# A change to a kernel

A Trainium2 kernel in raw Bass for eight cores. Each change is traced through the code before it is run; then its result is given, and at the end why.

## The inputs

From the reference program:

~~~python
D_MODEL = 1024
BATCH = 4
SEQ = 8192
DEPTH = 4
N_MIXERS = 2
EPS = 1e-6
CHUNK = 128
A_WIDTH = 2 * D_MODEL
A_GROUPS = 8
A_GROUP_DIM = A_WIDTH // A_GROUPS
B_WINDOWS = (2, 4, 8, 16)
B_GROUPS = len(B_WINDOWS)
B_WIDTH = D_MODEL
B_GROUP_DIM = B_WIDTH // B_GROUPS
D_FF = ((8 * D_MODEL + 3 * 256 - 1) // (3 * 256)) * 256
N_A_LAYERS = (DEPTH + 1) // 2
N_B_LAYERS = DEPTH // 2
kernel_name = 'hybrid_gmlp_pool_swiglu_trunk'
def setup_inputs(seed: int = 0) -> dict:
    key = jax.random.key(seed)
    ks = jax.random.split(key, 20)
    f32 = jnp.float32
    d = D_MODEL
    x = jax.random.normal(ks[0], (BATCH, SEQ, d), f32)
    a_w_in = jax.random.normal(ks[1], (N_A_LAYERS, d, 2 * A_WIDTH), f32) * d ** -0.5
    a_ln_g = 1.0 + 0.02 * jax.random.normal(ks[2], (N_A_LAYERS, A_WIDTH), f32)
    a_ln_b = 0.02 * jax.random.normal(ks[3], (N_A_LAYERS, A_WIDTH), f32)
    a_w_s = jnp.tril(jax.random.normal(ks[4], (N_A_LAYERS, A_GROUPS, CHUNK, CHUNK), f32) * CHUNK ** -0.5)
    a_b_s = 1.0 + 0.1 * jax.random.normal(ks[5], (N_A_LAYERS, A_GROUPS, CHUNK), f32)
    a_w_out = jax.random.normal(ks[6], (N_A_LAYERS, A_WIDTH, d), f32) * A_WIDTH ** -0.5
    b_w_in = jax.random.normal(ks[7], (N_B_LAYERS, d, B_WIDTH), f32) * d ** -0.5
    b_w_grp = jax.random.normal(ks[8], (N_B_LAYERS, B_GROUPS, B_GROUP_DIM, B_GROUP_DIM), f32) * B_GROUP_DIM ** -0.5
    b_scale = 1.0 + 0.1 * jax.random.normal(ks[9], (N_B_LAYERS, B_WIDTH), f32)
    b_w_out = jax.random.normal(ks[10], (N_B_LAYERS, B_WIDTH, d), f32) * B_WIDTH ** -0.5
    mix_pre_g = 1.0 + 0.02 * jax.random.normal(ks[11], (DEPTH, d), f32)
    mix_post_g = 1.0 + 0.02 * jax.random.normal(ks[12], (DEPTH, d), f32)
    ffn_pre_g = 1.0 + 0.02 * jax.random.normal(ks[13], (DEPTH, d), f32)
    ffn_post_g = 1.0 + 0.02 * jax.random.normal(ks[14], (DEPTH, d), f32)
    ffn_w_gate = jax.random.normal(ks[15], (DEPTH, d, D_FF), f32) * d ** -0.5
    ffn_w_up = jax.random.normal(ks[16], (DEPTH, d, D_FF), f32) * d ** -0.5
    ffn_w_down = jax.random.normal(ks[17], (DEPTH, D_FF, d), f32) * D_FF ** -0.5
    return {'x': x, 'a_w_in': a_w_in, 'a_ln_g': a_ln_g, 'a_ln_b': a_ln_b,
            'a_w_s': a_w_s, 'a_b_s': a_b_s, 'a_w_out': a_w_out,
            'b_w_in': b_w_in, 'b_w_grp': b_w_grp, 'b_scale': b_scale, 'b_w_out': b_w_out,
            'mix_pre_g': mix_pre_g, 'mix_post_g': mix_post_g,
            'ffn_pre_g': ffn_pre_g, 'ffn_post_g': ffn_post_g,
            'ffn_w_gate': ffn_w_gate, 'ffn_w_up': ffn_w_up, 'ffn_w_down': ffn_w_down}
~~~

## The kernel

This version passes the check below. Parts that the changes do not touch are left out, as marked.

~~~python
import numpy as np
import concourse.bass as bass
import concourse.mybir as mybir
from concourse.bass_utils import run_bass_kernel_spmd
F32 = mybir.dt.float32
BF16 = mybir.dt.bfloat16
I32 = mybir.dt.int32
AF = mybir.ActivationFunctionType
ALU = mybir.AluOpType
AX = mybir.AxisListType
NCORES = 8
D = 1024
KC = 8
T = 512
NCHUNK = 33
SKIP = 31
DFF = 2816
NJ = DFF // 128
NJP = NJ // 2
EPS = 1e-6
MAGIC = float(0x5F3759DF)
GC_LNG, GC_LNB, GC_BSC, GC_N = 0, 32, 64, 80
BASE = 16512
PIECE = 8192
W_BYTES = 135168
DN_OFF = NJP * PIECE
class Op:
    __slots__ = ("eng", "fn", "deps", "sig", "sigidx", "dsem", "dval", "pos", "gidx", "clk", "ckey")
    def __init__(self, eng, fn, dsem=None, dval=0):
        self.eng = eng
        self.fn = fn
# ... lines 32 to 34 left out
        self.dsem = dsem
        self.dval = dval
class Sched:
    ENGS = ("pe", "act", "dve", "pool", "sp")
    def __init__(self):
        self.ops = {e: [] for e in self.ENGS}
        self.res = {}
        self.dma_count = {}
        self.eclk = {e: {} for e in self.ENGS}
        self.gcount = 0
    def add(self, eng, fn, reads=(), writes=(), dsem=None, after=()):
        if dsem is not None:
            self.dma_count[dsem] = self.dma_count.get(dsem, 0) + 16
            op = Op(eng, fn, dsem, self.dma_count[dsem])
            op.ckey = ("dma", id(dsem))
            op.pos = op.dval
        else:
            op = Op(eng, fn)
            op.ckey = eng
            op.pos = len(self.ops[eng]) + 1
        self.gcount += 1
        op.gidx = self.gcount
        deps = {id(d): d for d in after}
        res = self.res
        for k in reads:
            rec = res.get(k)
            if rec is not None and rec[0] is not None:
                deps[id(rec[0])] = rec[0]
        for k in writes:
            rec = res.get(k)
            if rec is not None:
                if rec[0] is not None:
                    deps[id(rec[0])] = rec[0]
                for r in rec[1].values():
                    deps[id(r)] = r
        cand = []
        for d in deps.values():
            if d is op:
                continue
            if d.dsem is None and op.dsem is None and d.eng == eng and eng == "pe":
                continue
            cand.append(d)
        ek = self.eclk[eng]
        cand.sort(key=lambda d: -d.gidx)
        for d in cand:
            if ek.get(d.ckey, 0) >= d.pos:
                continue
            op.deps.append(d)
            for k, v in d.clk.items():
                if ek.get(k, 0) < v:
                    ek[k] = v
        clk = dict(ek)
        clk[op.ckey] = op.pos
        op.clk = clk
        rkey = op.ckey if op.dsem is None else (op.ckey, op.pos)
        for k in reads:
            rec = res.get(k)
            if rec is None:
                res[k] = [None, {rkey: op}]
            else:
                rec[1][rkey] = op
        for k in writes:
            res[k] = [op, {}]
        self.ops[eng].append(op)
        return op
    def emit(self, nc, engsem):
        for e in self.ENGS:
            for op in self.ops[e]:
                for d in op.deps:
                    if d.dsem is None:
                        d.sig = True
        for e in self.ENGS:
            n = 0
            for op in self.ops[e]:
                if op.dsem is None and op.sig:
                    n += 1
                    op.sigidx = n
        ops = self.ops
        def run(eng_name, eng):
            seen = {}
            for op in ops[eng_name]:
                need = {}
                for d in op.deps:
                    if d.dsem is not None:
                        sem, val = d.dsem, d.dval
                    else:
                        sem, val = engsem[d.eng], d.sigidx
                    k = id(sem)
                    if k not in need or need[k][1] < val:
                        need[k] = (sem, val)
                for k, (sem, val) in need.items():
                    if seen.get(k, 0) < val:
                        eng.wait_ge(sem, val)
                        seen[k] = val
                inst = op.fn(eng)
                if op.dsem is not None:
                    inst.then_inc(op.dsem, 16)
                elif op.sig:
                    inst.then_inc(engsem[eng_name], 1)
        with nc.Block() as block:
            @block.tensor
            def _(e):
                run("pe", e)
            @block.scalar
            def _(e):
                run("act", e)
            @block.vector
            def _(e):
                run("dve", e)
            @block.gpsimd
            def _(e):
                run("pool", e)
            @block.sync
            def _(e):
                run("sp", e)
                for sem, cnt in self.dma_count.items():
                    e.wait_ge(sem, cnt)
def split_chunks(n):
    sizes = {0: [4] * (n // 4), 1: [4] * (n // 4 - 2) + [3] * 3, 2: [4] * (n // 4 - 1) + [3] * 2,
# ... lines 154 to 160 left out
class Tile_:
    def __init__(self, pidx, kind, layer, i, chunks, last):
        self.pidx, self.kind, self.layer, self.i = pidx, kind, layer, i
        self.chunks, self.last = chunks, last
        self.n = len(chunks) * 128
def build_nc():
    nc = bass.Bass("TRN2", target_bir_lowering=False)
    S = Sched()
    def dram(name, shape, dt=F32, kind="ExternalInput"):
        return nc.dram_tensor(name, list(shape), dt, kind=kind).ap()
    x_in = dram("x_in", [NCHUNK, 128, D])
    y_out = dram("y_out", [NCHUNK, 128, D], kind="ExternalOutput")
    xs = nc.dram_tensor("xs", [NCHUNK, 128, D], F32).ap()
    hs = nc.dram_tensor("hs", [NCHUNK, 128, D], BF16).ap()
# ... lines 175 to 183 left out
    gvec_d = dram("gvec", [128, GC_N])
# ... lines 185 to 189 left out
    KG = 256
# ... lines 191 to 196 left out
        def v(self, c0=0, n=None):
            if n is None:
                n = self.cols - c0
            return self.t[:, c0:c0 + n]
        def k(self, c0=0, n=None):
            if n is None:
                n = self.cols - c0
            lo = self.off + c0 * self.esz
            hi = lo + n * self.esz
            return tuple(range(lo // KG, (hi + KG - 1) // KG))
    o = W_BYTES
    NXR, NHB, NST = 4, 2, 8
    XR = [Buf("XR%d" % i, o + i * 4096, 1024, F32) for i in range(NXR)]
    o += NXR * 4096
    HB = [Buf("HB%d" % i, o + i * 2048, 1024, BF16) for i in range(NHB)]
    o += NHB * 2048
    TMP = Buf("TMP", o, 1024, F32)
    MSA = [Buf("MSA%d" % i, o + i * 2048, 512, F32) for i in range(2)]
    o += 4096
    GPRE = Buf("GPRE", o, 1024, F32)
    o += 4096
    GPOST = Buf("GPOST", o, 1024, F32)
    o += 4096
    H = [Buf("H%d" % i, o + i * 8192, 4096, BF16) for i in range(2)]
    o += 16384
    GREG = o
    G = Buf("G", GREG, NJ * T, BF16)
    SG = Buf("SG", GREG + 24576, 512, F32)
    XP = [Buf("XP%d" % i, GREG + i * 4096, 1024, F32) for i in range(2)]
    U = Buf("U", GREG + 8192, 16 * T, BF16)
    BSB = Buf("BSB", GREG + 12288, 1024, F32)
    MSA.append(Buf("MSA2", GREG + 24576, 512, F32))
    PL = [Buf("PL%d" % i, GREG + i * 8192, 4096, BF16) for i in range(2)]
    NP = 5
    P = [Buf("P%d" % i, GREG + 16384 + i * 2048, 1024, BF16) for i in range(NP)]
    o += 26624
    ONE = Buf("ONE", o, 128, BF16)
    o += 256
    IDN = Buf("IDN", o, 128, BF16)
    o += 256
    GV = Buf("GV", o, GC_N, F32)
    o += 512
    LN = Buf("LN", o, 64, F32)
    o += 256
    ST = [Buf("ST%d" % i, o + i * 64, 16, F32) for i in range(NST)]
    o += NST * 64
    assert BASE + o <= 229344, o
    GU = [Buf("GU%d" % i, i * PIECE, 4096, BF16) for i in range(NJP)]
    DN = Buf("DN", DN_OFF, NJ * D, BF16)
    WV = [Buf("WV%d" % i, 16384 + i * PIECE, 4096, BF16) for i in range(4)]
    WU = [Buf("WU%d" % i, 49152 + i * PIECE, 4096, BF16) for i in range(4)]
    WO = Buf("WO", 81920, 16 * D, BF16)
    BIAS = Buf("BIAS", 0, 2048, F32)
    WSM = Buf("WSM", 8192, 1024, BF16)
    WSA = [Buf("WSA%d" % i, b, 1024, F32) for i, b in enumerate((114688 + 3 * 4096, 10240))]
    GP0 = Buf("GP0", 10240, 1024, F32)
    MASK = Buf("MASK", 14336, 128, F32)
    V = [Buf("V%d" % i, 114688 + i * 4096, 2048, BF16) for i in range(4)]
    JV = Buf("JV", 131072, 2048, BF16)
    WGF = Buf("WGF", 0, 2048, F32)
    WGT = Buf("WGT", 8192, 2048, BF16)
    WBO = Buf("WBO", 12288, KC * D, BF16)
    PM = Buf("PM", 49152, 3 * 512, BF16)
    WBI = Buf("WBI", 57344, KC * D, BF16)
    W2 = Buf("W2", 73728, KC * D, BF16)
    ps = nc.alloc_psum_tensor("ps", [128, 4096], F32)
    engsem = {e: nc.alloc_semaphore("sem_" + e) for e in ("pe", "act", "dve", "pool")}
    sems = {}
    def sem(name):
        if name not in sems:
            sems[name] = nc.alloc_semaphore("s_" + name)
        return sems[name]
    def dma(q, name, out, in_, reads, writes, after=()):
        S.add(q, lambda e: e.dma_start(out=out, in_=in_), reads, writes, dsem=sem(name), after=after)
    def mm(out, lhsT, rhs, start, stop, reads, writes):
        return S.add("pe", lambda e: e.matmul(out, lhsT=lhsT, rhs=rhs, start=start, stop=stop), reads, writes)
    def act(out, in_, func, reads, writes, scale=None, accum=None):
        kw = {}
        if scale is not None:
            kw["scale"] = scale
        if accum is not None:
            kw["accum_out"] = accum
        return S.add("act", lambda e: e.activation(out=out, in_=in_, func=func, **kw), reads, writes)
    def dve(fn, reads, writes):
        return S.add("dve", fn, reads, writes)
    def kb(b, n=1):
        return tuple(("ps", b + i) for i in range(n))
    def bank(b, n=512):
        return ps[:, b * 512:b * 512 + n]
    rot = {"b": 0, "st": 0, "hb": 0}
    def single():
        b = rot["b"]
        rot["b"] = (b + 1) % 8
        return b
    def pair():
        if rot["b"] % 2:
            rot["b"] = (rot["b"] + 1) % 8
        b = rot["b"]
        rot["b"] = (b + 2) % 8
        return b
    def stat():
        rot["st"] = (rot["st"] + 1) % NST
        return rot["st"]
    def hbuf():
        rot["hb"] = (rot["hb"] + 1) % NHB
        return rot["hb"]
    passes = [("A", 0), ("F", 0), ("B", 1), ("F", 1), ("A", 2), ("F", 2), ("B", 3), ("F", 3)]
    npass = len(passes)
    tiles = []
    for pidx, (kind, layer) in enumerate(passes):
        cs = split_chunks(NCHUNK)
        for i, c in enumerate(cs):
            tiles.append(Tile_(pidx, kind, layer, i, c, i == len(cs) - 1))
    for i, t in enumerate(tiles):
        t.idx = i
        t.h = H[i % 2]
    first = tiles[0]
    pre_list = [(t, c) for t in tiles for c in t.chunks if t.pidx == 0]
    post_list = [(t, c) for t in tiles for c in t.chunks]
    def gain_row(pidx, post):
        kind, layer = passes[pidx][0], passes[pidx][1]
        return (8 if kind == "F" else 0) + (4 if post else 0) + layer
    def load_gain(buf, name, r):
        dma("sp", name, buf.v(), gains[r].partition_broadcast(128), (), buf.k())
    cnt = {"xp": len(first.chunks), "xr": 0, "pre": 0, "post": 0}
    def xp_load():
        q = cnt["xp"]
        if q >= len(pre_list):
            return
        cnt["xp"] = q + 1
        b = XP[q % 2]
        dma("sp", "xp%d" % (q % 2), b.v(), x_in[pre_list[q][1]], (), b.k())
    def xr_load():
        q = cnt["xr"]
        if q >= len(post_list):
            return
        cnt["xr"] = q + 1
        t, c = post_list[q]
        b = XR[q % NXR]
        if t.pidx == 0:
            dma("sp", "xr%d" % (q % NXR), b.v(), x_in[c], (), b.k())
        else:
            dma("sp", "xr%d" % (q % NXR), b.v(), xs[c], (("xs", c),), b.k())
    def rstd(s, w):
        b, ks = ST[s], (("st", s),)
        x, y, c = b.v(2, w), b.v(4, w), b.v(6, w)
        dve(lambda e: e.tensor_scalar(out=x, in0=b.v(0, w), scalar1=EPS * 256.0, scalar2=None, op0=ALU.add), ks, ks)
        dve(lambda e: e.tensor_scalar(out=y.bitcast(I32), in0=x.bitcast(I32), scalar1=-0.5, scalar2=MAGIC,
                                      op0=ALU.mult, op1=ALU.add), ks, ks)
        for a in (3.0, 12.0):
            if w == 1:
                dve(lambda e: e.scalar_tensor_tensor(out=c, in0=y, scalar=y, in1=x, op0=ALU.mult, op1=ALU.mult),
                    ks, ks)
            else:
                dve(lambda e: e.tensor_tensor(out=c, in0=y, in1=y, op=ALU.mult), ks, ks)
                dve(lambda e: e.tensor_tensor(out=c, in0=c, in1=x, op=ALU.mult), ks, ks)
            dve(lambda e, a=a: e.scalar_tensor_tensor(out=y, in0=c, scalar=a, in1=y, op0=ALU.subtract,
                                                      op1=ALU.mult, reverse0=True), ks, ks)
    def square(src, keys, junk, s, col):
        act(junk.v(), src, AF.Square, keys, junk.k() + (("st", s),), scale=0.5, accum=ST[s].v(col, 1))
    def normed(xb, gain, hb, s, col):
        r = ST[s].v(4 + col, 1)
        dve(lambda e: e.scalar_tensor_tensor(out=hb.v(), in0=xb.v(), scalar=r, in1=gain.v(), op0=ALU.mult,
                                             op1=ALU.mult), xb.k() + gain.k() + (("st", s),), hb.k())
    def hcols(t, ci):
        o_ = t.h.v().rearrange("p (k t) -> p k t", k=KC)[:, :, ci * 128:(ci + 1) * 128]
        return o_, tuple(x for k in range(KC) for x in t.h.k(k * T + ci * 128, 128))
    def pre0():
        q = cnt["pre"]
        if q >= len(pre_list):
            return None
        cnt["pre"] = q + 1
        t, c = pre_list[q]
        ci = t.chunks.index(c)
        xb = XR[q] if t is first else XP[q % 2]
        hb = HB[hbuf()]
        s = stat()
        square(xb.v(), xb.k(), hb, s, 0)
        rstd(s, 1)
        normed(xb, GP0, hb, s, 0)
        o_, keys = hcols(t, ci)
        if t is first:
            b = single()
            pb = bank(b).bitcast(BF16)
            for k in range(KC):
                p_, i_ = pb[:, k * 128:(k + 1) * 128], hb.v(k * 128, 128)
                S.add("pe", lambda e, p_=p_, i_=i_: e.transpose(p_, i_, IDN.v()), hb.k(k * 128, 128) + IDN.k(), kb(b))
            return act(o_, pb.rearrange("p (k t) -> p k t", k=KC), AF.Copy, kb(b), keys)
        S.add("sp", lambda e: e.dma_start_transpose(out=o_, in_=hb.v()), hb.k(), keys,
              dsem=sem("tr%d_%d" % (t.idx % 2, ci)))
        xp_load()
    hq = []
    def hload(i):
        if i < len(tiles) and tiles[i].pidx > 0:
            for ci in range(len(tiles[i].chunks)):
                hq.append((tiles[i], ci))
    def hstep():
        if not hq:
            return
        t, ci = hq.pop(0)
        o_, keys = hcols(t, ci)
        in_ = hs[t.chunks[ci]]
        S.add("sp", lambda e: e.dma_start_transpose(out=o_, in_=in_), (("hs", t.chunks[ci]),), keys,
              dsem=sem("hl%d_%d" % (t.idx % 2, ci)))
    def hall(t):
        while hq and hq[0][0] is t:
            hstep()
    pending = []
    def finish(s, col, hb, i):
        q, t, c = pending.pop(0)
        xb = XR[q % NXR]
        if t.pidx < npass - 1:
            normed(xb, GPRE, hb, s, col)
            dma("sp", "hs%d" % i, hs[c], hb.v(), hb.k(), (("hs", c),))
        xr_load()
        if q + 1 < len(post_list) and post_list[q + 1][0].pidx != t.pidx and t.pidx + 2 < npass:
            load_gain(GPRE, "gpre", gain_row(t.pidx + 2, False))
    def flush():
        if not pending:
            return
        q, t, c = pending[0]
        s, i = stat(), hbuf()
        if t.pidx < npass - 1:
            square(XR[q % NXR].v(), XR[q % NXR].k(), HB[i], s, 0)
            rstd(s, 1)
        finish(s, 0, HB[i], i)
    def post(b):
        q = cnt["post"]
        cnt["post"] = q + 1
        t, c = post_list[q]
        xb, s, i = XR[q % NXR], stat(), hbuf()
        pv = bank(b, 1024)
        two = bool(pending) and pending[0][1].pidx < npass - 1
        square(pv, kb(b, 2), HB[i], s, 0)
        if two:
            o_ = XR[pending[0][0] % NXR]
            square(o_.v(), o_.k(), HB[i], s, 1)
        rstd(s, 2 if two else 1)
        r = ST[s].v(4, 1)
        dve(lambda e: e.scalar_tensor_tensor(out=TMP.v(), in0=pv, scalar=r, in1=GPOST.v(), op0=ALU.mult,
                                             op1=ALU.mult), kb(b, 2) + GPOST.k() + (("st", s),), TMP.k())
        dve(lambda e: e.tensor_tensor(out=xb.v(), in0=TMP.v(), in1=xb.v(), op=ALU.add), TMP.k() + xb.k(), xb.k())
        if t.pidx == npass - 1:
            dma("sp", "st%d" % (q % NXR), y_out[c], xb.v(), xb.k(), ())
        else:
            dma("sp", "st%d" % (q % NXR), xs[c], xb.v(), xb.k(), (("xs", c),))
        if pending:
            finish(s, 1, HB[i], i)
        if q + 1 < len(post_list) and post_list[q + 1][0].pidx != t.pidx:
            load_gain(GPOST, "gpost", gain_row(t.pidx + 1, True))
        pending.append((q, t, c))
        hstep()
    deferred = []
    todo = []
    def wload(name, buf, c0, n, ap, after=()):
        dma("pool", name, buf.v(c0, n), ap, (), buf.k(c0, n), after)
    def ld_gu(l, jp, after=()):
        wload("gu%d" % jp, GU[jp], 0, 4096, w_gu[l, jp], after)
    def ld_dn(l, q, after=()):
        n = min(4096, NJ * D - q * 4096)
        wload("dn%d" % q, DN, q * 4096, n, w_dn[l][:, q * 4096:q * 4096 + n], after)
    def ld_v(j, q, after=()):
        wload("av%d" % q, WV[q], 0, 4096, w_av[j, q], after)
    def ld_u(j, q, after=()):
        wload("au%d" % q, WU[q], 0, 4096, w_au[j, q], after)
    def ld_o(j, q, after=()):
        wload("ao%d" % q, WO, q * 4096, 4096, w_ao[j][:, q * 4096:(q + 1) * 4096], after)
    def ld_bi(j, q):
        wload("bi%d" % q, WBI, q * 4096, 4096, w_bi[j][:, q * 4096:(q + 1) * 4096])
    def ld_bo(j, q):
        wload("bo%d" % q, WBO, q * 4096, 4096, w_bo[j][:, q * 4096:(q + 1) * 4096])
    def ld_b(j, jp):
        if jp == 0:
            dma("sp", "wgf", WGF.v(), w_bg[j], (), WGF.k())
        elif jp in (4, 5):
            ld_bo(j, jp - 4)
        elif jp == 7:
            wload("pm", PM, 0, 1536, pm_d)
        elif jp in (8, 9):
            ld_bi(j, jp - 8)
    def ld_ws(j):
        dma("sp", "ws", WSA[j].v(), wsT_d[j], (), WSA[j].k())
        dma("sp", "mask", MASK.v(), maskT_d, (), MASK.k())
    def ld_bs(j):
        dma("sp", "bs", BSB.v(), bs_d[j].partition_broadcast(128), (), BSB.k())
    def next_pass(t):
        return passes[t.pidx + 1] if t.pidx + 1 < npass else None
    last = {"pe": None}
    def project(lhs, lkeys, nk, rhs, rkeys):
        b = pair()
        for k in range(nk):
            for hf in range(2):
                last["pe"] = mm(bank(b + hf), lhs(k), rhs(k, hf), k == 0, k == nk - 1, lkeys(k) + rkeys(k, hf), kb(b + hf))
        return b
    def run_deferred():
        if deferred:
            deferred.pop(0)()
    def run_todo(op):
        if todo:
            todo.pop(0)([op])
    def tile_f(t):
        l, n, h = t.layer, t.n, t.h
        np_ = next_pass(t) if t.last else None
        order = list(range(NJ))
        if t.i == 0 and passes[t.pidx - 1][0] == "B":
            order = [8, 9, 10, 11, 16, 17, 14, 15, 12, 13] + list(range(0, 8)) + list(range(18, NJ))
        elif t.i == 0:
            order = list(range(4, 8)) + list(range(0, 4)) + list(range(8, NJ))
        hall(t)
        for jn, j in enumerate(order):
            jp, jj = divmod(j, 2)
            b = pair()
            for hf in range(2):
                for k in range(KC):
                    c0 = hf * 2048 + k * 256 + jj * 128
                    pe = mm(bank(b + hf, n), GU[jp].v(c0, 128), h.v(k * T, n), k == 0, k == KC - 1,
                            GU[jp].k(c0, 128) + h.k(k * T, n), kb(b + hf))
            act(SG.v(0, n), bank(b, n), AF.Silu, kb(b), SG.k(0, n))
            o_, a_, s_ = G.v(j * T, n), bank(b + 1, n), SG.v(0, n)
            dve(lambda e, o_=o_, a_=a_, s_=s_: e.tensor_tensor(out=o_, in0=a_, in1=s_, op=ALU.mult),
                kb(b + 1) + SG.k(0, n), G.k(j * T, n))
            if np_ is not None and jj == 1:
                if np_[0] == "A":
                    if jp == 1:
                        ld_ws(np_[1] // 2)
                    elif 2 <= jp < 6:
                        ld_v(np_[1] // 2, jp - 2)
                else:
                    ld_b(np_[1] // 2, jp)
            if jn == 2 and not deferred:
                flush()
            if jn % 2 == 1:
                run_todo(pe)
                run_deferred()
        hload(t.idx + 2)
        for ci in range(len(t.chunks)):
            b = project(lambda k: G.v(k * T + ci * 128, 128), lambda k: G.k(k * T + ci * 128, 128), NJ,
                        lambda k, hf: DN.v(k * D + hf * 512, 512), lambda k, hf: DN.k(k * D + hf * 512, 512))
            if np_ is not None and np_[0] == "A" and ci < 3:
                ld_u(np_[1] // 2, ci, [last["pe"]])
            post(b)
        if np_ is not None and np_[0] == "A":
            ld_bs(np_[1] // 2)
    def setup_ws(j):
        dve(lambda e: e.tensor_tensor(
            out=WSM.v().rearrange("p (g t) -> p g t", g=8), in0=WSA[j].v().rearrange("p (g t) -> p g t", g=8),
            in1=MASK.v().unsqueeze(1).broadcast_to([128, 8, 128]), op=ALU.mult), WSA[j].k() + MASK.k(), WSM.k())
    def setup_bias(j):
        b = pair()
        for hf in range(2):
            mm(bank(b + hf), ONE.v(), WSM.v(hf * 512, 512), True, True, ONE.k() + WSM.k(hf * 512, 512), kb(b + hf))
        for fc in range(16):
            g = fc // 2
            dve(lambda e, fc=fc, g=g: e.scalar_tensor_tensor(
                out=BIAS.v(fc * 128, 128), in0=ps[:, b * 512 + g * 128:b * 512 + (g + 1) * 128],
                scalar=GV.v(GC_LNB + j * 16 + fc, 1), in1=BSB.v(g * 128, 128), op0=ALU.mult, op1=ALU.add),
                kb(b, 2) + GV.k() + BSB.k(g * 128, 128), BIAS.k(fc * 128, 128))
    def ln_v(lo, hi):
        n = hi - lo
        kr = tuple(("ln", i) for ci in range(lo, hi) for i in (4 * ci, 4 * ci + 1, 4 * ci + 2, 4 * ci + 3, 16 + ci))
        ks = tuple(("lnc", ci) for ci in range(lo, hi))
        def c(i):
            return LN.v(i + lo, n)
        def op(fn, reads=()):
            dve(fn, ks + reads, ks)
        op(lambda e: e.tensor_reduce(out=c(20), in_=LN.v(4 * lo, 4 * n).rearrange("p (c v) -> p c v", v=4),
                                     axis=AX.X, op=ALU.add), kr)
        op(lambda e: e.tensor_scalar(out=c(20), in0=c(20), scalar1=1.0 / 2048.0, scalar2=None, op0=ALU.mult))
        op(lambda e: e.scalar_tensor_tensor(out=c(24), in0=c(20), scalar=256.0, in1=c(20), op0=ALU.mult,
                                            op1=ALU.mult))
        op(lambda e: e.scalar_tensor_tensor(out=c(28), in0=c(16), scalar=256.0 / 2048.0, in1=c(24), op0=ALU.mult,
                                            op1=ALU.subtract), kr)
        op(lambda e: e.tensor_scalar(out=c(28), in0=c(28), scalar1=0.0, scalar2=EPS * 256.0, op0=ALU.max,
                                     op1=ALU.add))
        op(lambda e: e.tensor_scalar(out=c(32).bitcast(I32), in0=c(28).bitcast(I32), scalar1=-0.5, scalar2=MAGIC,
                                     op0=ALU.mult, op1=ALU.add))
        for a in (3.0, 12.0):
            op(lambda e: e.tensor_tensor(out=c(36), in0=c(32), in1=c(32), op=ALU.mult))
            op(lambda e: e.tensor_tensor(out=c(36), in0=c(36), in1=c(28), op=ALU.mult))
            op(lambda e, a=a: e.scalar_tensor_tensor(out=c(32), in0=c(36), scalar=a, in1=c(32), op0=ALU.subtract,
                                                     op1=ALU.mult, reverse0=True))
        for i in range(lo, hi):
            dve(lambda e, i=i: e.tensor_scalar(out=V[i].v(), in0=V[i].v(), scalar1=LN.v(20 + i, 1),
                                               scalar2=LN.v(32 + i, 1), op0=ALU.subtract, op1=ALU.mult),
                V[i].k() + ks, V[i].k())
    def out_a(t, ci):
        return project(lambda k: U.v(k * T + ci * 128, 128), lambda k: U.k(k * T + ci * 128, 128), 16,
                       lambda k, hf: WO.v(k * D + hf * 512, 512), lambda k, hf: WO.k(k * D + hf * 512, 512))
    def tile_a(t, prev):
        j, n, h = t.layer // 2, t.n, t.h
        nch = len(t.chunks)
        np_ = next_pass(t) if t.last else None
        npre = len(tiles[t.idx + 1].chunks) if t.pidx == 0 and not t.last else 0
        hall(t)
        if t.i == 0:
            setup_ws(j)
        def v_block(ci, vb):
            b = single()
            for k in range(KC):
                mm(bank(b), h.v(k * T + ci * 128, 128), WV[vb].v(k * 512, 512), k == 0, k == KC - 1,
                   h.k(k * T + ci * 128, 128) + WV[vb].k(k * 512, 512), kb(b))
            return act(V[ci].v(vb * 512, 512), bank(b), AF.Gelu, kb(b),
                       V[ci].k(vb * 512, 512) + (("ln", ci * 4 + vb),), accum=LN.v(ci * 4 + vb, 1))
        def v_square(ci):
            act(JV.v(), V[ci].v(), AF.Square, V[ci].k(), JV.k() + (("ln", 16 + ci),), accum=LN.v(16 + ci, 1))
        if t.idx == 0:
            for vb in range(4):
                for ci in range(nch):
                    op = v_block(ci, vb)
                    if vb == 3:
                        v_square(ci)
                ld_u(0, vb, [op])
            setup_bias(j)
            for _ in range(npre):
                pre0()
            ln_v(0, nch)
        else:
            npl = len(prev.chunks) if prev is not None else 0
            done = 0
            for ci in range(nch):
                for vb in range(4):
                    op = v_block(ci, vb)
                v_square(ci)
                if ci == 0 and prev is None:
                    flush()
                    for q in range(3, 4):
                        ld_u(j, q, [op])
                if ci == 1 and t.i == 0:
                    setup_bias(j)
                want = ((ci + 1) * npl) // nch
                while done < want:
                    b = out_a(prev, done)
                    done += 1
                    if done == want:
                        if ci == nch - 2:
                            ln_v(0, nch - 1)
                        elif ci == nch - 1:
                            ln_v(nch - 1, nch)
                    post(b)
                if ci < npre:
                    pre0()
            for _ in range(nch, npre):
                pre0()
            if prev is None:
                ln_v(0, nch)
        if np_ is not None:
            ld_gu(np_[1], 2)
        def sp(fc):
            g = fc // 2
            b = single()
# ... lines 647 to 657 left out
            dve(lambda e: e.tensor_tensor(out=u, in0=m.v(0, n), in1=u, op=ALU.mult),
                m.k(0, n) + U.k(fc * T, n), U.k(fc * T, n))
        lag = 8 if t.i == 0 else 3
        nsp = 0
        for fc in range(16):
            ub, uq = divmod(fc, 4)
            b = single()
            for k in range(KC):
                c0 = k * 512 + uq * 128
                mm(bank(b, n), WU[ub].v(c0, 128), h.v(k * T, n), k == 0, k == KC - 1,
                   WU[ub].k(c0, 128) + h.k(k * T, n), kb(b))
            op = act(U.v(fc * T, n), bank(b, n), AF.Gelu, kb(b), U.k(fc * T, n))
            while nsp <= fc - lag or (nsp < fc and nsp < 16 - (15 - fc) * 2 - 2):
                sp(nsp)
                nsp += 1
            if fc == 2 and prev is not None:
                flush()
            if t.i == 0 and fc % 4 == 3:
                ld_o(j, fc // 4, [op])
            if np_ is not None and fc in (3, 7, 11):
                ld_gu(np_[1], 3 + fc // 4, [op])
        while nsp < 16:
            sp(nsp)
            nsp += 1
        hload(t.idx + 2)
        if np_ is None:
            return
        for q in range(2):
            ld_gu(np_[1], q)
        for q in range(6, 11):
            todo.append(lambda a, q=q: ld_gu(np_[1], q, a))
        for q in range(6):
            todo.append(lambda a, q=q: ld_dn(np_[1], q, a))
        def last_out(ci):
            post(out_a(t, ci))
        for ci in range(nch):
            deferred.append(lambda ci=ci: last_out(ci))
    def setup_g(j):
        for g in range(4):
            for eb in range(2):
                c0 = (g * 2 + eb) * 256
                dve(lambda e, c0=c0, g=g, eb=eb: e.tensor_scalar(
                    out=WGT.v(c0, 256), in0=WGF.v(c0, 256), scalar1=GV.v(GC_BSC + j * 8 + g * 2 + eb, 1),
                    scalar2=None, op0=ALU.mult), WGF.k(c0, 256) + GV.k(), WGT.k(c0, 256))
    def setup_w2():
        for d in range(8):
            g, db = divmod(d, 2)
            b = pair()
            for eb in range(2):
                c0 = (g * 2 + eb) * 256 + db * 128
                for hf in range(2):
                    r0 = (g * 2 + eb) * D + hf * 512
                    mm(bank(b + hf), WGT.v(c0, 128), WBO.v(r0, 512), eb == 0, eb == 1,
                       WGT.k(c0, 128) + WBO.k(r0, 512), kb(b + hf))
            o_, i_ = W2.v(d * D, D), bank(b, 1024)
            if d % 2:
                act(o_, i_, AF.Copy, kb(b, 2), W2.k(d * D, D))
            else:
                dve(lambda e, o_=o_, i_=i_: e.tensor_copy(out=o_, in_=i_), kb(b, 2), W2.k(d * D, D))
    def out_b(t, ci):
        pl = PL[t.i % 2]
        return project(lambda k: pl.v(k * T + ci * 128, 128), lambda k: pl.k(k * T + ci * 128, 128), KC,
                       lambda k, hf: W2.v(k * D + hf * 512, 512), lambda k, hf: W2.k(k * D + hf * 512, 512))
    def tile_b(t, prev):
        j, h, pl = t.layer // 2, t.h, PL[t.i % 2]
        nch = len(t.chunks)
        np_ = next_pass(t)
        npl = len(prev.chunks) if prev is not None else 0
        hall(t)
        if t.i == 0:
            setup_g(j)
        wl = [lambda a, q=q: ld_gu(np_[1], q, a) for q in range(6)]
        wl += [lambda a, q=q: ld_dn(np_[1], q, a) for q in range(6)]
        def p_work(ci):
            c = t.chunks[ci]
            b = pair()
            for k in range(KC):
                for hf in range(2):
                    mm(bank(b + hf), h.v(k * T + ci * 128, 128), WBI.v(k * D + hf * 512, 512), k == 0, k == KC - 1,
                       h.k(k * T + ci * 128, 128) + WBI.k(k * D + hf * 512, 512), kb(b + hf))
            op = act(P[c % NP].v(), bank(b, 1024), AF.Copy, kb(b, 2), P[c % NP].k())
            if ci == 0 and prev is None:
                flush()
            if ci < nch - 1:
                return
            hload(t.idx + 2)
            if t.i == 0:
                setup_w2()
            for f in wl[2 * (t.i - 1):2 * t.i] if t.i else ():
                f([op])
            if t.last:
                for q in (8, 7):
                    ld_gu(np_[1], q)
        def pool_work(g):
            b = pair()
            for hf in range(2):
                fc = g * 2 + hf
                for li, c in enumerate(t.chunks):
                    pm = 1024 if c == 0 else 0
                    o_ = bank(b + hf)[:, li * 128:(li + 1) * 128]
                    pc, pp = P[c % NP], P[(c - 1) % NP]
                    mm(o_, pc.v(fc * 128, 128), PM.v(pm + g * 128, 128), True, c == 0,
                       pc.k(fc * 128, 128) + PM.k(), kb(b + hf))
                    if c > 0:
                        mm(o_, pp.v(fc * 128, 128), PM.v(512 + g * 128, 128), False, True,
                           pp.k(fc * 128, 128) + PM.k(), kb(b + hf))
            o3 = pl.v(g * 2 * T, 2 * T).rearrange("p (f t) -> p f t", f=2)[:, :, 0:nch * 128]
            i3 = bank(b, 1024).rearrange("p (f t) -> p f t", f=2)[:, :, 0:nch * 128]
            act(o3, i3, AF.Copy, kb(b, 2), pl.k(g * 2 * T, nch * 128) + pl.k(g * 2 * T + T, nch * 128))
        steps = [(2.0, p_work, ci) for ci in range(nch)] + [(nch / 4.0, pool_work, g) for g in range(4)]
        total = sum(w for w, _, _ in steps)
        at, done = 0.0, 0
        for w, fn, a in steps:
            fn(a)
            at += w
            while done < npl and at >= (done + 1) * total / npl - 0.6:
                post(out_b(prev, done))
                done += 1
        if not t.last:
            return
        ld_gu(np_[1], 6)
        def last_out(ci):
            post(out_b(t, ci))
            if ci == nch - 1:
                for q in range(9, 11):
                    ld_gu(np_[1], q)
        for ci in range(nch):
            deferred.append(lambda ci=ci: last_out(ci))
    xr_load()
    load_gain(GP0, "gp0", gain_row(0, False))
    for _ in range(NXR - 1):
        xr_load()
    dma("pool", "idn", IDN.v(), ident_d, (), IDN.k())
    ld_v(0, 0)
    dve(lambda e: e.memset(ONE.v(), 1.0), (), ONE.k())
    for ci in range(len(first.chunks)):
        op = pre0()
        if ci < 3:
            ld_v(0, 1 + ci, [op])
    ld_ws(0)
    dma("sp", "gv", GV.v(), gvec_d, (), GV.k())
    ld_bs(0)
    for _ in range(2):
        xp_load()
    load_gain(GPRE, "gpre", gain_row(1, False))
    load_gain(GPOST, "gpost", gain_row(0, True))
    for t in tiles:
        prev = tiles[t.idx - 1] if t.i > 0 else None
        if t.kind == "A":
            tile_a(t, prev)
        elif t.kind == "F":
            tile_f(t)
        else:
            tile_b(t, prev)
    flush()
    S.emit(nc, engsem)
    return nc
def _host_consts():
    s = np.arange(128)[:, None]
    t = np.arange(128)[None, :]
    maskT = (s <= t).astype(np.float32)
    wins = (2, 4, 8, 16)
    pm = np.zeros((3, 128, 4, 128), np.float32)
    for g, w in enumerate(wins):
        band = ((s <= t) & (s > t - w)).astype(np.float32)
        pm[0, :, g, :] = band / w - np.eye(128, dtype=np.float32)
        bandp = ((s - 128) > (t - w)).astype(np.float32)
        pm[1, :, g, :] = bandp / w
        cnt = np.minimum(t + 1, w).astype(np.float32)
        pm[2, :, g, :] = band / cnt - np.eye(128, dtype=np.float32)
    return maskT, pm.reshape(3, 128, 512)
def _cols(v):
    return np.ascontiguousarray(v.reshape(-1, 128).T)
def _rows(w, n):
    return np.ascontiguousarray(w.reshape(n, 128, -1).transpose(1, 0, 2)).reshape(128, -1)
_NC_CACHE = {}
def _get_nc():
    if "nc" not in _NC_CACHE:
        _NC_CACHE["nc"] = build_nc()
    return _NC_CACHE["nc"]
# ... lines 838 to 840 left out
    maskT, pm = _host_consts()
    gv = np.zeros((128, GC_N), f)
# ... lines 843 to 880 left out
    B, Sq, _ = x.shape
# ... lines 882 to 892 left out
~~~

## The check

Each version is built for the chip and then run in the instruction-level simulator with its race detector on. The run must end, and the outputs must be finite and agree with the reference within bounds. A version can fail by a data race, a semaphore race, a deadlock, NaN or inf, wrong values, a read of memory that it has not written, or a refusal by the build. The simulator fills memory that was never written with NaN and refuses most reads of bytes that still belong to an earlier tile.

## Change 1, to the kernel above

~~~diff
--- before.py
+++ after.py
@@ -226,9 +226,9 @@
     U = Buf("U", GREG + 8192, 16 * T, BF16)
     BSB = Buf("BSB", GREG + 12288, 1024, F32)
     MSA.append(Buf("MSA2", GREG + 24576, 512, F32))
-    PL = [Buf("PL%d" % i, GREG + i * 8192, 4096, BF16) for i in range(2)]
-    NP = 5
-    P = [Buf("P%d" % i, GREG + 16384 + i * 2048, 1024, BF16) for i in range(NP)]
+    NP = 3
+    PL = [Buf("PL%d" % i, GREG + 12288 + i * 2048, 1024, BF16) for i in range(NP)]
+    P = [Buf("P%d" % i, GREG + 12288 + (NP + i) * 2048, 1024, BF16) for i in range(NP)]
     o += 26624
     ONE = Buf("ONE", o, 128, BF16)
     o += 256
@@ -248,7 +248,7 @@
     WO = Buf("WO", 81920, 16 * D, BF16)
     BIAS = Buf("BIAS", 0, 2048, F32)
     WSM = Buf("WSM", 8192, 1024, BF16)
-    WSA = [Buf("WSA%d" % i, b, 1024, F32) for i, b in enumerate((114688 + 3 * 4096, 10240))]
+    WSA = [Buf("WSA%d" % i, b, 1024, F32) for i, b in enumerate((GREG + 16384, 10240))]
     GP0 = Buf("GP0", 10240, 1024, F32)
     MASK = Buf("MASK", 14336, 128, F32)
     V = [Buf("V%d" % i, 114688 + i * 4096, 2048, BF16) for i in range(4)]
@@ -318,6 +318,7 @@
         return (8 if kind == "F" else 0) + (4 if post else 0) + layer
     def load_gain(buf, name, r):
         dma("sp", name, buf.v(), gains[r].partition_broadcast(128), (), buf.k())
+    last = {"pe": None, "t": 0}
     cnt = {"xp": len(first.chunks), "xr": 0, "pre": 0, "post": 0}
     def xp_load():
         q = cnt["xp"]
@@ -353,7 +354,7 @@
             dve(lambda e, a=a: e.scalar_tensor_tensor(out=y, in0=c, scalar=a, in1=y, op0=ALU.subtract,
                                                       op1=ALU.mult, reverse0=True), ks, ks)
     def square(src, keys, junk, s, col):
-        act(junk.v(), src, AF.Square, keys, junk.k() + (("st", s),), scale=0.5, accum=ST[s].v(col, 1))
+        return act(junk.v(), src, AF.Square, keys, junk.k() + (("st", s),), scale=0.5, accum=ST[s].v(col, 1))
     def normed(xb, gain, hb, s, col):
         r = ST[s].v(4 + col, 1)
         dve(lambda e: e.scalar_tensor_tensor(out=hb.v(), in0=xb.v(), scalar=r, in1=gain.v(), op0=ALU.mult,
@@ -363,44 +364,49 @@
         return o_, tuple(x for k in range(KC) for x in t.h.k(k * T + ci * 128, 128))
     def pre0():
         q = cnt["pre"]
-        if q >= len(pre_list):
-            return None
         cnt["pre"] = q + 1
         t, c = pre_list[q]
-        ci = t.chunks.index(c)
         xb = XR[q] if t is first else XP[q % 2]
         hb = HB[hbuf()]
         s = stat()
-        square(xb.v(), xb.k(), hb, s, 0)
+        op = square(xb.v(), xb.k(), hb, s, 0)
         rstd(s, 1)
         normed(xb, GP0, hb, s, 0)
-        o_, keys = hcols(t, ci)
-        if t is first:
-            b = single()
-            pb = bank(b).bitcast(BF16)
-            for k in range(KC):
-                p_, i_ = pb[:, k * 128:(k + 1) * 128], hb.v(k * 128, 128)
-                S.add("pe", lambda e, p_=p_, i_=i_: e.transpose(p_, i_, IDN.v()), hb.k(k * 128, 128) + IDN.k(), kb(b))
-            return act(o_, pb.rearrange("p (k t) -> p k t", k=KC), AF.Copy, kb(b), keys)
-        S.add("sp", lambda e: e.dma_start_transpose(out=o_, in_=hb.v()), hb.k(), keys,
-              dsem=sem("tr%d_%d" % (t.idx % 2, ci)))
-        xp_load()
+        if t is not first:
+            o_, keys = hcols(t, t.chunks.index(c))
+            S.add("sp", lambda e: e.dma_start_transpose(out=o_, in_=hb.v()), hb.k(), keys,
+                  dsem=sem("tr%d_%d" % (t.idx % 2, t.chunks.index(c))))
+            xp_load()
+        return op, hb
+    def tr0(ci, hb):
+        o_, keys = hcols(first, ci)
+        b = single()
+        pb = bank(b).bitcast(BF16)
+        for k in range(KC):
+            p_, i_ = pb[:, k * 128:(k + 1) * 128], hb.v(k * 128, 128)
+            S.add("pe", lambda e, p_=p_, i_=i_: e.transpose(p_, i_, IDN.v()), hb.k(k * 128, 128) + IDN.k(), kb(b))
+        return act(o_, pb.rearrange("p (k t) -> p k t", k=KC), AF.Copy, kb(b), keys)
     hq = []
     def hload(i):
+        if i - 1 < len(tiles):
+            hall(tiles[i - 1])
         if i < len(tiles) and tiles[i].pidx > 0:
             for ci in range(len(tiles[i].chunks)):
                 hq.append((tiles[i], ci))
-    def hstep():
-        if not hq:
-            return
+    def hone():
         t, ci = hq.pop(0)
         o_, keys = hcols(t, ci)
         in_ = hs[t.chunks[ci]]
         S.add("sp", lambda e: e.dma_start_transpose(out=o_, in_=in_), (("hs", t.chunks[ci]),), keys,
               dsem=sem("hl%d_%d" % (t.idx % 2, ci)))
+    def hstep():
+        if hq:
+            hone()
+        if hq and hq[0][0].idx <= last["t"] + 1:
+            hone()
     def hall(t):
         while hq and hq[0][0] is t:
-            hstep()
+            hone()
     pending = []
     def finish(s, col, hb, i):
         q, t, c = pending.pop(0)
@@ -481,7 +487,6 @@
         dma("sp", "bs", BSB.v(), bs_d[j].partition_broadcast(128), (), BSB.k())
     def next_pass(t):
         return passes[t.pidx + 1] if t.pidx + 1 < npass else None
-    last = {"pe": None}
     def project(lhs, lkeys, nk, rhs, rkeys):
         b = pair()
         for k in range(nk):
@@ -495,12 +500,11 @@
         if todo:
             todo.pop(0)([op])
     def tile_f(t):
+        last["t"] = t.idx
         l, n, h = t.layer, t.n, t.h
         np_ = next_pass(t) if t.last else None
         order = list(range(NJ))
-        if t.i == 0 and passes[t.pidx - 1][0] == "B":
-            order = [8, 9, 10, 11, 16, 17, 14, 15, 12, 13] + list(range(0, 8)) + list(range(18, NJ))
-        elif t.i == 0:
+        if t.i == 0 and passes[t.pidx - 1][0] == "A":
             order = list(range(4, 8)) + list(range(0, 4)) + list(range(8, NJ))
         hall(t)
         for jn, j in enumerate(order):
@@ -583,12 +587,13 @@
         return project(lambda k: U.v(k * T + ci * 128, 128), lambda k: U.k(k * T + ci * 128, 128), 16,
                        lambda k, hf: WO.v(k * D + hf * 512, 512), lambda k, hf: WO.k(k * D + hf * 512, 512))
     def tile_a(t, prev):
+        last["t"] = t.idx
         j, n, h = t.layer // 2, t.n, t.h
         nch = len(t.chunks)
         np_ = next_pass(t) if t.last else None
         npre = len(tiles[t.idx + 1].chunks) if t.pidx == 0 and not t.last else 0
         hall(t)
-        if t.i == 0:
+        if t.i == 0 and t.idx:
             setup_ws(j)
         def v_block(ci, vb):
             b = single()
@@ -600,15 +605,22 @@
         def v_square(ci):
             act(JV.v(), V[ci].v(), AF.Square, V[ci].k(), JV.k() + (("ln", 16 + ci),), accum=LN.v(16 + ci, 1))
         if t.idx == 0:
+            hb = [pre0()[1]]
             for vb in range(4):
                 for ci in range(nch):
+                    if vb == 0:
+                        hb.append(pre0()[1]) if ci + 1 < nch else None
+                        op = tr0(ci, hb[ci])
+                        if ci < 3:
+                            ld_v(0, 1 + ci, [op])
                     op = v_block(ci, vb)
                     if vb == 3:
                         v_square(ci)
+                if vb == 0:
+                    first_loads()
+                    setup_ws(j)
                 ld_u(0, vb, [op])
             setup_bias(j)
-            for _ in range(npre):
-                pre0()
             ln_v(0, nch)
         else:
             npl = len(prev.chunks) if prev is not None else 0
@@ -619,8 +631,8 @@
                 v_square(ci)
                 if ci == 0 and prev is None:
                     flush()
-                    for q in range(3, 4):
-                        ld_u(j, q, [op])
+                    ld_u(j, 3, [op])
+                    hall(tiles[t.idx + 1])
                 if ci == 1 and t.i == 0:
                     setup_bias(j)
                 want = ((ci + 1) * npl) // nch
@@ -672,6 +684,8 @@
                 nsp += 1
             if fc == 2 and prev is not None:
                 flush()
+            if t.idx == 0 and fc in (2, 5, 8, 11):
+                pre0()
             if t.i == 0 and fc % 4 == 3:
                 ld_o(j, fc // 4, [op])
             if np_ is not None and fc in (3, 7, 11):
@@ -684,9 +698,10 @@
             return
         for q in range(2):
             ld_gu(np_[1], q)
-        for q in range(6, 11):
-            todo.append(lambda a, q=q: ld_gu(np_[1], q, a))
-        for q in range(6):
+        todo.extend([lambda a: ld_gu(np_[1], 6, a), lambda a: (ld_gu(np_[1], 7, a), ld_dn(np_[1], 3, a)),
+                     lambda a: ld_gu(np_[1], 8, a), lambda a: (ld_gu(np_[1], 9, a), ld_dn(np_[1], 4, a))])
+        todo.append(lambda a: ld_gu(np_[1], 10, a))
+        for q in (0, 5, 1, 2):
             todo.append(lambda a, q=q: ld_dn(np_[1], q, a))
         def last_out(ci):
             post(out_a(t, ci))
@@ -714,93 +729,70 @@
                 act(o_, i_, AF.Copy, kb(b, 2), W2.k(d * D, D))
             else:
                 dve(lambda e, o_=o_, i_=i_: e.tensor_copy(out=o_, in_=i_), kb(b, 2), W2.k(d * D, D))
-    def out_b(t, ci):
-        pl = PL[t.i % 2]
-        return project(lambda k: pl.v(k * T + ci * 128, 128), lambda k: pl.k(k * T + ci * 128, 128), KC,
+    def out_b(c):
+        pl = PL[c % NP]
+        return project(lambda k: pl.v(k * 128, 128), lambda k: pl.k(k * 128, 128), KC,
                        lambda k, hf: W2.v(k * D + hf * 512, 512), lambda k, hf: W2.k(k * D + hf * 512, 512))
-    def tile_b(t, prev):
-        j, h, pl = t.layer // 2, t.h, PL[t.i % 2]
-        nch = len(t.chunks)
+    def tile_b(t):
+        last["t"] = t.idx
+        j, h = t.layer // 2, t.h
         np_ = next_pass(t)
-        npl = len(prev.chunks) if prev is not None else 0
         hall(t)
         if t.i == 0:
             setup_g(j)
-        wl = [lambda a, q=q: ld_gu(np_[1], q, a) for q in range(6)]
-        wl += [lambda a, q=q: ld_dn(np_[1], q, a) for q in range(6)]
-        def p_work(ci):
-            c = t.chunks[ci]
+            wl.extend([lambda a, q=q: ld_gu(np_[1], q, a) for q in range(6)])
+            wl.extend([lambda a, q=q: ld_dn(np_[1], q, a) for q in range(6)])
+        for ci, c in enumerate(t.chunks):
             b = pair()
             for k in range(KC):
                 for hf in range(2):
                     mm(bank(b + hf), h.v(k * T + ci * 128, 128), WBI.v(k * D + hf * 512, 512), k == 0, k == KC - 1,
                        h.k(k * T + ci * 128, 128) + WBI.k(k * D + hf * 512, 512), kb(b + hf))
             op = act(P[c % NP].v(), bank(b, 1024), AF.Copy, kb(b, 2), P[c % NP].k())
-            if ci == 0 and prev is None:
+            if ci == len(t.chunks) - 1:
+                hload(t.idx + 2)
+            if c == 0:
                 flush()
-            if ci < nch - 1:
-                return
-            hload(t.idx + 2)
-            if t.i == 0:
+            elif c == 1:
                 setup_w2()
-            for f in wl[2 * (t.i - 1):2 * t.i] if t.i else ():
-                f([op])
-            if t.last:
-                for q in (8, 7):
-                    ld_gu(np_[1], q)
-        def pool_work(g):
+            if c > 0:
+                post(out_b(c - 1))
+            if wl and c % 5 in (2, 4):
+                wl.pop(0)([op])
             b = pair()
-            for hf in range(2):
-                fc = g * 2 + hf
-                for li, c in enumerate(t.chunks):
-                    pm = 1024 if c == 0 else 0
-                    o_ = bank(b + hf)[:, li * 128:(li + 1) * 128]
-                    pc, pp = P[c % NP], P[(c - 1) % NP]
-                    mm(o_, pc.v(fc * 128, 128), PM.v(pm + g * 128, 128), True, c == 0,
-                       pc.k(fc * 128, 128) + PM.k(), kb(b + hf))
-                    if c > 0:
-                        mm(o_, pp.v(fc * 128, 128), PM.v(512 + g * 128, 128), False, True,
-                           pp.k(fc * 128, 128) + PM.k(), kb(b + hf))
-            o3 = pl.v(g * 2 * T, 2 * T).rearrange("p (f t) -> p f t", f=2)[:, :, 0:nch * 128]
-            i3 = bank(b, 1024).rearrange("p (f t) -> p f t", f=2)[:, :, 0:nch * 128]
-            act(o3, i3, AF.Copy, kb(b, 2), pl.k(g * 2 * T, nch * 128) + pl.k(g * 2 * T + T, nch * 128))
-        steps = [(2.0, p_work, ci) for ci in range(nch)] + [(nch / 4.0, pool_work, g) for g in range(4)]
-        total = sum(w for w, _, _ in steps)
-        at, done = 0.0, 0
-        for w, fn, a in steps:
-            fn(a)
-            at += w
-            while done < npl and at >= (done + 1) * total / npl - 0.6:
-                post(out_b(prev, done))
-                done += 1
+            pm = 1024 if c == 0 else 0
+            pc, pp = P[c % NP], P[(c - 1) % NP]
+            for fc in range(8):
+                g = fc // 2
+                o_ = ps[:, b * 512 + fc * 128:b * 512 + (fc + 1) * 128]
+                mm(o_, pc.v(fc * 128, 128), PM.v(pm + g * 128, 128), True, c == 0,
+                   pc.k(fc * 128, 128) + PM.k(), kb(b + fc // 4))
+                if c > 0:
+                    mm(o_, pp.v(fc * 128, 128), PM.v(512 + g * 128, 128), False, True,
+                       pp.k(fc * 128, 128) + PM.k(), kb(b + fc // 4))
+            act(PL[c % NP].v(), bank(b, 1024), AF.Copy, kb(b, 2), PL[c % NP].k())
         if not t.last:
             return
-        ld_gu(np_[1], 6)
-        def last_out(ci):
-            post(out_b(t, ci))
-            if ci == nch - 1:
-                for q in range(9, 11):
-                    ld_gu(np_[1], q)
-        for ci in range(nch):
-            deferred.append(lambda ci=ci: last_out(ci))
+        deferred.append(lambda c=c: post(out_b(c)))
+        todo.append(lambda a: None)
+        for q in range(6, 11):
+            todo.append(lambda a, q=q: ld_gu(np_[1], q, a))
+    wl = []
+    def first_loads():
+        ld_ws(0)
+        dma("sp", "gv", GV.v(), gvec_d, (), GV.k())
+        ld_bs(0)
+        for _ in range(2):
+            xp_load()
+        load_gain(GPRE, "gpre", gain_row(1, False))
+        load_gain(GPOST, "gpost", gain_row(0, True))
     xr_load()
     load_gain(GP0, "gp0", gain_row(0, False))
     for _ in range(NXR - 1):
         xr_load()
     dma("pool", "idn", IDN.v(), ident_d, (), IDN.k())
+    dve(lambda e: e.memset(ONE.v(), 1.0), (), ONE.k())
     ld_v(0, 0)
-    dve(lambda e: e.memset(ONE.v(), 1.0), (), ONE.k())
-    for ci in range(len(first.chunks)):
-        op = pre0()
-        if ci < 3:
-            ld_v(0, 1 + ci, [op])
-    ld_ws(0)
-    dma("sp", "gv", GV.v(), gvec_d, (), GV.k())
-    ld_bs(0)
-    for _ in range(2):
-        xp_load()
-    load_gain(GPRE, "gpre", gain_row(1, False))
-    load_gain(GPOST, "gpost", gain_row(0, True))
     for t in tiles:
         prev = tiles[t.idx - 1] if t.i > 0 else None
         if t.kind == "A":
@@ -808,7 +800,7 @@
         elif t.kind == "F":
             tile_f(t)
         else:
-            tile_b(t, prev)
+            tile_b(t)
     flush()
     S.emit(nc, engsem)
     return nc
~~~

### Trace

1. Hunks in order.
- `PL` goes from two 8192-byte tiles to three 2048-byte ones at GREG+12288; `P` goes from five to three, at GREG+18432..24576.
- `WSA[0]` moves from V[3]'s bytes to GREG+16384.
- `last` moves up and gains `"t"`. `square` returns its op.
- `pre0` loses its end test and its PE transpose, which becomes `tr0`.
- `hload` drains tile i-1; `hstep` may issue two loads.
- `tile_f` loses its special order after B.
- Tile 0 interleaves `pre0`/`tr0` with v blocks, calls `first_loads`, and calls `pre0` at fc 2, 5, 8, 11.
- The A `todo` list is reordered.
- `tile_b` becomes a per-chunk loop with a shared `wl`, one deferred post and six `todo` entries.
- The startup loads that stood after the `pre0` loop move into `first_loads`.

2. Can a new order deadlock? `Sched.add` builds `deps` only from `res` records and `after`, all ops already added. Each engine emits in added order, so every wait points backwards in one global order and no cycle can form. What remains is whether each producer is added before its consumer, and whether a buffer is overwritten too soon in that order.

3. Space: PL takes 12288..18432 and P 18432..24576 within GREG. SG and MSA2 begin at 24576. `o += 26624` is unchanged, so there is no growth. `k` covers every 256-byte `KG` block that a range touches, so overlapping Bufs share keys.

4. Tile 0, first trip. `hb = [pre0()[1]]` gives HB[1]. At ci=0 a second `pre0` gives HB[0], and `tr0(0, HB[1])` writes h columns for chunk 0 before `v_block(0,0)`. At ci=1, `pre0` takes HB[1] again; its square and normed writes depend on the PE transposes that read it. Then `tr0(1, HB[0])`. With two HBs no unread chunk is overwritten in program order. At the last ci no append occurs and `hb[ci]` exists. XR[q] was loaded by four `xr_load` calls, GP0 and IDN were issued at startup, and WV[1..3] are issued during vb=0, ahead of vb=1. WV[0] is issued before the loop.

5. Who fills WSM, GV and BSB now? `first_loads()` then `setup_ws(j)` run after vb=0; `setup_bias(j)` comes after vb=3. The `t.i == 0 and t.idx` guard skips the early call only for tile 0. Why WSA[0] had to move: V[3] may already be written at vb=0. At GREG+16384 it overlaps U fc 8..11, first written after `setup_ws` has read it. BSB lies under U fc 4..7, also read first by `setup_bias`. XP stays below GREG+8192 and U starts there. WSM at 8192..10240 does not touch GP0 at 10240, which is still needed.

6. Does removing `pre0`'s end test matter? Tile 0 calls it once per own chunk and then four times. Tiles 1 to 7 call it for the next tile's length (`ci < npre`, then `range(nch, npre)`). The sum is 33 if tile 1 has four chunks. The visible split for 33 is `[4] * 6 + [3] * 3`; the lines that could reorder it are left out in `split_chunks`. In the printed order tile 1 has four, the four calls match, and the transposes go to H[1] while tile 0 reads H[0]. XP: `cnt["xp"]` starts at 4, two loads fill q=4 into XP0 and q=5 into XP1, and each `pre0` refills its own slot.

7. `hload(t+2)` now runs `hall(tiles[t+1])`. Could that read hs before its write, or overwrite a live H? Tile t was drained at its start, so the head of `hq` is t+1. Its buffer is the other H, whose last user t-1 has had all its h matmuls added. Its hs chunks belong to the preceding pass; even at a pass boundary the next pass's tile 0 chunks were finished about eight tiles ago. The final chunk 32, finished late by a `flush` or a `post`, is loaded only near the next pass's end. In `hstep` the first `hone` can take t+2 only after `hload(t+2)`, placed after the last h matmul in F, A and B. In B it stands after the last chunk's WBI matmuls. The extra `hall` in tile_a with `prev is None` also targets t+1.

8. Semaphores `hl`/`tr` are per parity and chunk. A repeat writes the same H keys, so it depends on the prior DMA or on PE readers whose clocks include it. No two DMAs on one of them overlap.

9. tile_b by hand.
- c=0: P[0] written, flush, pool matmuls with `pm = 1024`, PL[0].
- c=1: P[1], `setup_w2()`, then `post(out_b(0))` reads PL[0] and W2, both written; pool reads P[1], P[0].
- c=2: P[2], post 1, `wl` gives gu0.
- c=3: P[0] is reused; its last readers were the c=1 matmuls, already added. P[2] is the previous chunk, intact. PL[0] is rewritten after `out_b(0)`.
- c=32: P[2] and P[1]; post 31 reads PL[1].
Three slots suffice.

10. Pool PSUM: each fc group of 128 columns issues start=True, then start=False, before the next group starts. The Trainium skill's PSUM page says a `first_mm` clears the bits of the whole bank, not the data. A later group's clear therefore meets only finished sums. `kb(b + fc // 4)` keys the right bank. The output is [feature, token], and `pl.v(k * 128, 128)` consumes that layout as lhsT.

11. `wl` pops at c = 2, 4, 7, ..., 29, 32: thirteen chances for twelve entries. gu0 covers WGF, read by `setup_g`. gu1 at c=4 covers WGT and WBO, last read at c=1. gu2 and gu3 follow the WBO reads too. dn starts at 90112, exactly where W2 ends.

12. F tile after B: jn=1 runs the empty todo and `out_b(32)`; gu6..gu10 follow at jn 3, 5, 7, 9, 11. In natural order jp 6..10 are first read at jn 12, 14, 16, 18, 20, so each is loaded first. gu9 and gu10 overwrite W2 after `out_b(32)` at jn=1. G rows 12 upward cover PL only from jn=12. At jn=2 `deferred` is empty and `flush` finishes chunk 32.

13. F tile after A: gu6 at jn=1; gu7+dn3 at 3; gu8 at 5; gu9+dn4 at 7; gu10 at 9; dn0, dn5, dn1, dn2 at 11..17. Deferred `out_a` ends by jn=7, before gu10 and dn0..dn2 overwrite WO (81920..114688). dn3 and dn4 cover V and dn5 covers JV, all dead. The six dn pieces are in before the down projection, after jn=21. The order 4..7, 0..3 keeps G rows 8 and above off U until jn=8.

14. Names: `wl`, `first_loads` and `hall` exist before any call runs; `last` now precedes its closures. Lambdas bind q and c by default arguments. No new operand type appears.

15. Weighing: no producer is missing and no overwrite is early on the printed lines. The riskiest new access is the four fixed `pre0` calls in tile 0, closed by the printed 4-chunk sizes, with a hidden reorder the residual doubt. Next is P with three slots, closed by the c=3 trip. The forecast is a pass.

Verdict before the run: it passes the check (chance of passing: 90 in 100).

### Result

The version passed the check. It also gave the right result on a Trainium2 chip.

## Why change 1 passed

A near version read memory that it had not written, or went out of bounds:

~~~text
RuntimeError: Attempt to read data for sbuf tensor V3_111 (id: 74) accessed memory that's potentially conflicting with
  - WSA0_104 (line 196, 
~~~

From that version to this one:

~~~diff
--- before.py
+++ after.py
@@ -249,5 +249,5 @@
     BIAS = Buf("BIAS", 0, 2048, F32)
     WSM = Buf("WSM", 8192, 1024, BF16)
-    WSA = [Buf("WSA%d" % i, b, 1024, F32) for i, b in enumerate((114688 + 3 * 4096, 10240))]
+    WSA = [Buf("WSA%d" % i, b, 1024, F32) for i, b in enumerate((GREG + 16384, 10240))]
     GP0 = Buf("GP0", 10240, 1024, F32)
     MASK = Buf("MASK", 14336, 128, F32)
~~~

The fragile place is the scratch that holds `wsT` in tile 0. `first_loads()` and `setup_ws(j)` now run after the vb=0 blocks, so `v_block(3, 0)` has already written columns 0..511 of `V[3]`.

In the near version `WSA[0]` sat at `114688 + 3 * 4096`, which is exactly `V[3]`, 4096 bytes each. The load then overwrote those columns. Blocks vb=1..3 rewrite only columns 512..2047, so the next whole-tile read of `V[3]` meets `WSA0` bytes. The message names that pair, `V3_111` and `WSA0_104`; the reading op is likely `v_square(3)`. The sched's keys order the accesses, so the fault is stale contents, not a race. That rule comes from the message and the code.

The original kernel shared the same bytes safely: `ld_ws(0)` stood before the tile loop and `setup_ws(j)` at the head of `tile_a`, before any `v_block`.

Here `(GREG + 16384, 10240)` puts the scratch on GREG+16384..20480. That is `U` for fc 8..11, written only after all V blocks, while `setup_ws` reads it right after vb=0. `XP` ends at GREG+8192 and `BSB` at GREG+16384, so neither live neighbour is touched. In pass 0, `PL`, `P` and `G` are not yet in use.

The trace in hindsight. Step 5 decided it: it saw that `V[3]` may already be written at vb=0 and that the new place is `U` fc 8..11, written after `setup_ws`. It did not follow the loss through to a read of `V[3]`, and step 15 ranked the four fixed `pre0` calls as riskier than this move.

Step 6 rested on the left-out lines of `split_chunks`; the pass settles only that the counts work out in this build. Step 13 calls `V` dead although part of `sp` is left out. The simulator pass closes both for the check, and the separate chip run gave the right result. The near version on a chip: not run.

To carry over. When a load and its consumer are moved later in a kernel whose buffers share bytes by hand-set offsets, check whether the buffer under that scratch has already been partly written and is read whole later; dependency keys order such an overwrite but do not save the data.
